# A change to a kernel

A Trainium2 kernel in raw Bass. Each change is traced through the code before it is run; then its result is given, and at the end why.

## The inputs

From the reference program:

~~~python
D_MODEL = 1024
BATCH = 1
SEQ = 256
DEPTH = 2
N_META = 16
PREFIX = 128
BLOCK_Q = 128
N_EVEN = (DEPTH + 1) // 2
N_ODD = DEPTH // 2
POOL_WINDOWS = (2, 4, 8, 16)
N_POOL = len(POOL_WINDOWS)
POOL_GROUP = D_MODEL // 8
POOL_WIDTH = N_POOL * POOL_GROUP
DIFF_HEADS = 4
DIFF_QK_DIM = D_MODEL // 16
DIFF_V_DIM = 2 * DIFF_QK_DIM
DIFF_QK_WIDTH = DIFF_HEADS * 2 * DIFF_QK_DIM
DIFF_WIDTH = DIFF_HEADS * DIFF_V_DIM
EVEN_IN = POOL_WIDTH + 2 * DIFF_QK_WIDTH + DIFF_WIDTH
EVEN_MIX = POOL_WIDTH + DIFF_WIDTH
GLA_HEADS = 4
GLA_DK = D_MODEL // 2 // GLA_HEADS
GLA_DV = D_MODEL // GLA_HEADS
GLA_RANK = 16
GLA_TAU = 16.0
GLA_CHUNK = 64
ODD_IN = 2 * GLA_HEADS * GLA_DK + 2 * GLA_HEADS * GLA_DV + GLA_RANK
N_EXPERTS = 16
N_GROUPS = 4
EXPERTS_PER_GROUP = N_EXPERTS // N_GROUPS
TOP_K = 2
D_EXPERT = 512
ALPHA = (2.0 * DEPTH) ** 0.25
BETA = (8.0 * DEPTH) ** -0.25
kernel_name = 'hybrid_pool_diffattn_gla_groupmoe_deepnorm'
_drawn_inputs = setup_inputs
def setup_inputs(seed: int = 0) -> dict:
    key = jax.random.key(seed)
    ks = jax.random.split(key, 32)
    def nrm(i, shape, scale):
        return jax.random.normal(ks[i], shape, jnp.float32) * scale
    ne, no = N_EVEN, N_ODD
    return {
        'x': nrm(0, (BATCH, SEQ, D_MODEL), 1.0),
        'meta': nrm(1, (N_META, D_MODEL), 1.0),
        'even_w_in': nrm(2, (ne, D_MODEL, EVEN_IN), D_MODEL ** -0.5),
        'pool_w': nrm(3, (ne, N_POOL, POOL_GROUP, POOL_GROUP), POOL_GROUP ** -0.5),
        'pool_scale': 1.0 + nrm(4, (ne, POOL_WIDTH), 0.02),
        'diff_lq1': nrm(5, (ne, DIFF_QK_DIM), 0.1),
        'diff_lk1': nrm(6, (ne, DIFF_QK_DIM), 0.1),
        'diff_lq2': nrm(7, (ne, DIFF_QK_DIM), 0.1),
        'diff_lk2': nrm(8, (ne, DIFF_QK_DIM), 0.1),
        'diff_subln': 1.0 + nrm(9, (ne, DIFF_V_DIM), 0.02),
        'even_w_out': nrm(10, (ne, EVEN_MIX, D_MODEL), EVEN_MIX ** -0.5 * BETA),
        'odd_w_in': nrm(11, (no, D_MODEL, ODD_IN), D_MODEL ** -0.5),
        'gla_gate_w2': nrm(12, (no, GLA_RANK, GLA_HEADS * GLA_DK), GLA_RANK ** -0.5),
        'gla_gate_b': nrm(13, (no, GLA_HEADS * GLA_DK), 0.1),
        'gla_head_norm': 1.0 + nrm(14, (no, GLA_DV), 0.02),
        'odd_w_out': nrm(15, (no, GLA_HEADS * GLA_DV, D_MODEL), (GLA_HEADS * GLA_DV) ** -0.5 * BETA),
        'ln_mix_g': 1.0 + nrm(16, (DEPTH, D_MODEL), 0.02),
        'ln_mix_b': nrm(17, (DEPTH, D_MODEL), 0.02),
        'ln_ffn_g': 1.0 + nrm(18, (DEPTH, D_MODEL), 0.02),
        'ln_ffn_b': nrm(19, (DEPTH, D_MODEL), 0.02),
        'router_w': nrm(20, (D_MODEL, N_EXPERTS), D_MODEL ** -0.5),
        'router_bias': nrm(21, (N_EXPERTS,), 0.01),
        'moe_w_gate': nrm(22, (DEPTH, N_EXPERTS, D_MODEL, D_EXPERT), D_MODEL ** -0.5),
        'moe_w_up': nrm(23, (DEPTH, N_EXPERTS, D_MODEL, D_EXPERT), D_MODEL ** -0.5),
        'moe_w_down': nrm(24, (DEPTH, N_EXPERTS, D_EXPERT, D_MODEL), D_EXPERT ** -0.5 * BETA),
    }
def setup_inputs(seed=0):
    import zlib
    import numpy as np
    out = dict(_drawn_inputs(seed))
    spreads = {}
    factors = {'pool_scale': 2.916,
     'diff_lq1': 8.0,
     'diff_lq2': 2.821,
     'diff_lk2': 4.288,
     'diff_subln': 3.346,
     'gla_gate_b': 5.823,
     'gla_head_norm': 8.0}
    for name, (base, spread) in spreads.items():
        noise = np.random.default_rng([zlib.crc32(name.encode()), seed]).standard_normal(out[name].shape)
        drawn = base * np.exp(spread * noise) if base else spread * noise
        out[name] = __import__('jax').numpy.asarray(drawn.astype(out[name].dtype))
    for name, factor in factors.items():
        out[name] = (out[name] * factor).astype(out[name].dtype)
    return out
~~~

## The kernel

This version passes the check below. Parts that the changes do not touch are left out, as marked.

~~~python
import math
from contextlib import ExitStack
import concourse.bass as bass
from concourse import mybir
F32 = mybir.dt.float32
BF16 = mybir.dt.bfloat16
I32 = mybir.dt.int32
ALU = mybir.AluOpType
ACT = mybir.ActivationFunctionType
AX = mybir.AxisListType
P = 128
D = 1024
KC = D // P
SEQ = 256
N_META = 16
T = N_META + SEQ
C0 = (N_META, N_META + P, 0)
ROWS = (P, P, N_META)
HEADS = 4
WINDOWS = (2, 4, 8, 16)
QK_DIM = 64
ATT_SCALE = QK_DIM ** -0.5
SLOPES = [2.0 ** (-8.0 * (h + 1) / HEADS) for h in range(HEADS)]
LAMBDA_INIT = 0.8 - 0.6 * math.exp(0.0)
NEG = -1e30
GLA_DV = D // HEADS
GLA_SCALE = float(P) ** -0.5
GLA_TAU = 16.0
GLA_RANK = 16
LEVELS = (64, 32, 16, 8, 4, 2, 1)
DEPTH = 2
ALPHA = (2.0 * DEPTH) ** 0.25
E = 16
GRP = 4
NG = E // GRP
SLOTS = 64
CAP = SLOTS
NR = 6
UNIT = 4096
GROUP_UNITS = 3 * GRP
BASE_MOE = (6, 6 + NG * GROUP_UNITS + 8)
BASE_ODD = BASE_MOE[0] + NG * GROUP_UNITS
def hybrid_trunk(nc, x, meta, even_w_in, pool_w, pool_scale, diff_lq1, diff_lk1, diff_lq2, diff_lk2,
                 diff_subln, even_w_out, odd_w_in, gla_gate_w2, gla_gate_b, gla_head_norm, odd_w_out,
                 ln_mix_g, ln_mix_b, ln_ffn_g, ln_ffn_b, router_w, router_bias,
                 moe_w_gate, moe_w_up, moe_w_down, out):
    with ExitStack() as ctx:
        def sb(name, shape, dt=F32):
            return ctx.enter_context(nc.sbuf_tensor(name, shape, dt))
        def sem(name):
            return ctx.enter_context(nc.semaphore(name))
        def per_layer(name):
            return [sem(f"{name}{layer}") for layer in range(DEPTH)]
        bank = ctx.enter_context(nc.psum_tensor("bank", [P, 8, 512], F32))
        ring = sb("ring", [P, NR, UNIT])
        htok = sb("htok", [P, 3, D])
        hT = sb("hT", [P, KC, T])
        gain = sb("gain", [P, 2, D])
        ident = sb("ident", [P, P])
        ones_bf = sb("ones_bf", [P, P], BF16)
        before_bf = sb("before_bf", [P, P], BF16)
        dist = sb("dist", [P, 3, T])
        iota_slot = sb("iota_slot", [P, SLOTS])
        iota_e = sb("iota_e", [P, E])
        iota_i = sb("iota_i", [P, T], I32)
        row_i = sb("row_i", [P, P], I32)
        level_mask = sb("level_mask", [P, len(LEVELS) + 1, P], I32)
        small = sb("small", [P, 32])
        rw = sb("rw", [P, KC, E])
        rbias = sb("rbias", [P, E])
        sub_b = sb("sub_b", [P, P])
        stats = sb("stats", [P, 3, 2, 6])
        mv = sb("mv", [P, 3, 2])
        rstd = sb("rstd", [P, 3, 1])
        nbias = sb("nbias", [P, 3, 1])
        lgT = sb("lgT", [E, T])
        lg = sb("lg", [P, 3, E])
        pr = sb("pr", [P, 3, E])
        sel = sb("sel", [P, 3, E])
        hi = sb("hi", [P, 3, 4, 2])
        lo = sb("lo", [P, 3, 4, 2])
        gs = sb("gs", [P, 3, 4])
        g2 = sb("g2", [P, 3, 4])
        r1 = sb("r1", [P, 3, 1])
        r2 = sb("r2", [P, 3, 1])
        t1 = sb("t1", [P, 3, E])
        t2 = sb("t2", [P, 3, E])
        picked = sb("picked", [P, 3, E])
        picked_bf = sb("picked_bf", [P, 3, E], BF16)
        weight = sb("weight", [P, 3, E])
        late_w = sb("late_w", [P, 3, E])
        slot_of = sb("slot_of", [P, 3, E])
        over = sb("over", [P, 2])
        over_i = sb("over_i", [P, 1], I32)
        SCR = 16000
        scratch = sb("scratch", [P, SCR])
        class Cut:
            def __init__(self):
                self.at = 0
            def __call__(self, *shape):
                n = 1
                for s in shape:
                    n *= s
                v = scratch[:, self.at:self.at + n]
                self.at += n
                assert self.at <= SCR, self.at
                if len(shape) == 2:
                    v = v.rearrange("p (a b) -> p a b", b=shape[1])
                if len(shape) == 3:
                    v = v.rearrange("p (a b c) -> p a b c", b=shape[1], c=shape[2])
                return v
        cut = Cut()
        PADW = N_META + T
        zpool = cut(4, PADW)
        poolA = cut(4, PADW)
        poolB = cut(4, PADW)
        pcount = cut(4, N_META)
        zq = cut(4, T)
        zk = cut(4, T)
        v0 = cut(3, 512)
        yT = cut(8, T)
        s_sb = cut(8, T).rearrange("p (b m) k -> p b m k", b=2)
        pd = cut(2, T)
        pT = cut(2, 3, P)
        o_tok = cut(3, 512)
        pw_sb = cut(4, P)
        sq0 = cut(P)
        lam_v = cut(4, QK_DIM)
        lam_t = cut(2, QK_DIM)
        ss0 = cut(12)
        mx = cut(6, 4)
        sums = cut(6, 4)
        rs = cut(6, 4)
        rstd0 = cut(12)
        cut = Cut()
        qT = cut(4, SEQ)
        kT = cut(4, T)
        bT = cut(4, T)
        la = cut(4, T)
        vt = cut(3, D)
        rt = cut(2, D)
        dec = cut(4, SEQ)
        ql = cut(4, SEQ)
        kl = cut(4, SEQ)
        att = cut(8, P)
        att01 = cut(4, P)
        ss1 = cut(8)
        rstd1 = cut(8)
        glr = cut(T)
        hn_b = cut(GLA_DV)
        g2w = cut(512)
        gb_sb = cut(4)
        glw = cut(KC, GLA_RANK)
        at = Cut()
        og = at(2, D)
        at.at = 1024 + 1088
        attM = at(4, SEQ)
        at.at = 1024 + 3 * 1088 + 3 * D + 2 * D
        ogT = at(8, SEQ)
        cut = Cut()
        yacc = cut(3, D)
        xg = cut(KC, GRP * SLOTS)
        onehot = cut(3, GRP * SLOTS)
        whot = cut(3, GRP * SLOTS)
        act_sb = cut(2, 512)
        actT = cut(4, P)
        o_sb = cut(D)
        whotT = cut(2, T)
        ymeta = cut(SEQ)
        late_act = cut(T)
        meta_row = scratch[:, cut.at:cut.at + D]
        late_g = cut(KC, P)
        late_u = cut(KC, P)
        late_d = cut(D)
        eps_ln, eps_rms, lam1, lam2, nlam, one = (small[:, i:i + 1] for i in range(6))
        ring_in = [sem(f"ring_in{i}") for i in range(NR)]
        x_in, meta_in, par_in, par1_in, gain_in = (sem(n) for n in ("x_in", "meta_in", "par_in", "par1_in", "gain_in"))
        dve_c, act_c, pool_c = sem("dve_c"), sem("act_c"), sem("pool_c")
        const_ok, lvl_ok = sem("const_ok"), sem("lvl_ok")
        hT_pe, hT_act = sem("hT_pe"), sem("hT_act")
        h_ready = sem("h_ready")
        pj0_pe, pj0_dve, pj0_act = sem("pj0_pe"), sem("pj0_dve"), sem("pj0_act")
        pj1_pe, pj1_dve, pj1_act = sem("pj1_pe"), sem("pj1_dve"), sem("pj1_act")
        out0, out1 = (pj0_dve, pj0_act), (pj1_dve, pj1_act)
        pooled, poolmm, poolev = sem("pooled"), sem("poolmm"), sem("poolev")
        lam_e, lam_s = sem("lam_e"), sem("lam_s")
        at_s, at_b, at_m, at_e, at_pd = sem("at_s"), sem("at_b"), sem("at_m"), sem("at_e"), sem("at_pd")
        at_t, at_te, at_o, at_oe = sem("at_t"), sem("at_te"), sem("at_o"), sem("at_oe")
        o_ss, o_rs, o_n = sem("o_ss"), sem("o_rs"), sem("o_n")
        yt_pe, yt_dve, yt_act = sem("yt_pe"), sem("yt_dve"), sem("yt_act")
        mix_pe, mix_dve = sem("mix_pe"), sem("mix_dve")
        var_ok, sd_ok, nb_ok, xn_ok, xg_ok = (sem(n) for n in ("var_ok", "sd_ok", "nb_ok", "xn_ok", "xg_ok"))
        ym_zero, ym_out = sem("ym_zero"), sem("ym_out")
        lgt_pe, lgt_ev, lg_pe, lg_ev = sem("lgt_pe"), sem("lgt_ev"), sem("lg_pe"), sem("lg_ev")
        lg_max, lg_exp, pick_ok, pos_pe, route_ok = (sem(n) for n in ("lg_max", "lg_exp", "pick_ok", "pos_pe", "route_ok"))
        slot_ok, flag_ok = sem("slot_ok"), sem("flag_ok")
        yinit = sem("yinit")
        s_ready, sw_ready = per_layer("s_ready"), per_layer("sw_ready")
        gth_pe, gth_ev = per_layer("gth_pe"), per_layer("gth_ev")
        gate_pe, up_pe, silu_ok, act_ok = per_layer("gate_pe"), per_layer("up_pe"), per_layer("silu_ok"), per_layer("act_ok")
        t_pe, t_ev, w_pe, w_ev = per_layer("t_pe"), per_layer("t_ev"), per_layer("w_pe"), per_layer("w_ev")
        d_pe, d_ev, sc_pe, sc_ev = per_layer("d_pe"), per_layer("d_ev"), per_layer("sc_pe"), per_layer("sc_ev")
        gla_ga, gla_ab, gla_e, gla_ln, gla_b = (sem(n) for n in ("gla_ga", "gla_ab", "gla_e", "gla_ln", "gla_b"))
        lv_d, lv_e, lv_q, lv_k, lv_pe, lv_ev, lv_act = (sem(n) for n in ("lv_d", "lv_e", "lv_q", "lv_k", "lv_pe", "lv_ev", "lv_act"))
        go_pe, go_ev, rg_s, rg_ok, ogt_ok, ogt_pe, ogt_ev = (sem(n) for n in (
            "go_pe", "go_ev", "rg_s", "rg_ok", "ogt_ok", "ogt_pe", "ogt_ev"))
        stored = sem("stored")
        late_in = per_layer("late_in")
        lt_g, lt_u, lt_s, lt_m, lt_pe, lt_ev = (per_layer(n) for n in ("lt_g", "lt_u", "lt_s", "lt_m", "lt_pe", "lt_ev"))
        block = ctx.enter_context(nc.Block())
        def in_unit(w, n):
            return w[0][:, 512 * n:512 * (n + 1)].rearrange("(kc p) n -> p kc n", p=P)
        def unit(n):
            return ring[:, n % NR, :].rearrange("p (kc n) -> p kc n", kc=KC)
        def arrived(eng, n):
            eng.wait_ge(ring_in[n % NR], 16 * (n // NR + 1))
        J0 = ([("Q", h, "da"[h % 2]) for h in range(4)] + [("K", h, "da"[h % 2]) for h in range(4)]
              + [("V", tt, "a") for tt in (2, 0, 1)] + [("U", g, "a") for g in (3, 2, 1, 0)])
        J1 = ([("G", 0, "d")] + [("A", h, "g") for h in range(4)] + [("Q", h, "da"[h % 2]) for h in range(4)]
              + [("K", h, "da"[h % 2]) for h in range(4)] + [("V", (n, tt), "da"[tt]) for n in range(2) for tt in range(2)]
              + [("M", 0, "a")] + [("R", (n, tt), "da"[tt]) for n in range(2) for tt in range(2)])
        NV = 13
        def job_out(eng, jobs, sems, n):
            by = jobs[n][2]
            sem_of = {"d": sems[0], "a": sems[1], "g": gla_ga}[by]
            eng.wait_ge(sem_of, len([m for m in range(n + 1) if jobs[m][2] == by]))
        def meta_quarters(pe, dst, src, w):
            for kc in range(KC):
                for q in range(4):
                    wq = w(kc, q)
                    mm = pe.matmul(dst[32 * q:32 * q + N_META, 0:wq.shape[-1]], src[:, kc, 0:N_META], wq,
                                   start=(kc == 0), stop=(kc == KC - 1), skip_group_check=True)
            return mm
        def halves(v, w):
            return v.rearrange("p h (m t) -> p h m t", t=2 * w)
        def key_factors(eng, lv):
            w = LEVELS[lv]
            eng.wait_ge(lv_e, lv + 1)
            if lv == 0:
                job_out(eng, J1, out1, 11)
                job_out(eng, J1, out1, 12)
                eng.wait_ge(lv_k, 1)
            else:
                eng.wait_ge(lv_pe, 2 * lv)
            eng.tensor_tensor(halves(kl, w)[:, :, :, 0:w], halves(kT[:, :, N_META:T], w)[:, :, :, 0:w],
                              halves(dec, w)[:, :, :, 0:w], ALU.mult).then_inc(lv_k, 1)
        STEPS = [(0, 0), (0, 1), (1, 0), (1, 1), (2, 0), (2, 1)]
        KEYS = ([2, 0], [2, 0, 1], [2])
        FFN_ORDER = (0, 2, 1)
        TURN_BANK = (6, 0, 2)
        def scatter_order(layer, last):
            if last:
                return [(0, 0), (0, 1)] + [(2, 2)] * (layer == 0) + [(1, 0), (1, 1)]
            return [(0, 0), (1, 0), (0, 1), (1, 1)] + [(2, 2)] * (layer == 0)
        def late(eng, layer):
            L = layer
            tiles = ((2, 0, 1), (0, 1))[layer]
            nt = len(tiles)
            c = 0 if layer == 0 else N_META
            eng.wait_ge(flag_ok, layer + 1)
            flag = eng.value_load(over_i[0:1, 0:1], min_val=0, max_val=1)
            with eng.If(flag > 0):
                if eng is nc.vector:
                    dve_prime = nc.vector.memset(small[:, 31:32], 0.0)
                    dve_prime.then_inc(lt_ev[L], 1)
                with eng.Fori(0, E) as e:
                    for fc in range(4):
                        (late_pe if eng is nc.tensor else late_act_part if eng is nc.scalar else late_dve)(eng, L, tiles, nt, c, e, fc)
                if eng is nc.vector:
                    nc.vector.wait_ge(lt_ev[L], 1 + 8 * nt * E)
        def late_pe(pe, L, tiles, nt, c, e, fc):
            pe.wait_ge(gth_ev[L], 4)
            pe.wait_ge(late_in[L], e * 192 + 48 * (fc + 1))
            pe.wait_ge(lt_ev[L], e * (8 * nt) + (2 * nt * fc + 1))
            for b, (w, done) in enumerate(((late_g, lt_g), (late_u, lt_u))):
                for kc in range(KC):
                    mm = pe.matmul(bank[:, b, c:T], w[:, kc, :], hT[:, kc, c:T], start=(kc == 0), stop=(kc == KC - 1))
                mm.then_inc(done[L], 1)
            pe.wait_ge(lt_m[L], e * 4 + fc + 1)
            for i, tt in enumerate(tiles):
                for n in range(2):
                    pe.matmul(bank[0:ROWS[tt], 2 + 2 * i + n, :], late_act[:, C0[tt]:C0[tt] + ROWS[tt]],
                              late_d[:, 512 * n:512 * (n + 1)], start=True, stop=True).then_inc(lt_pe[L], 1)
        def late_act_part(act, L, tiles, nt, c, e, fc):
            act.wait_ge(lt_ev[L], e * (8 * nt) + (2 * nt * fc + 1))
            cols = slice(P * fc, P * (fc + 1))
            for dst, w in ((late_g, moe_w_gate), (late_u, moe_w_up)):
                act.dma_start(dst, w[L][bass.ds(e, 1)].rearrange("e (kc p) n -> p (e kc) n", p=P)[:, :, cols]).then_inc(late_in[L], 16)
            act.dma_start(late_d, moe_w_down[L][bass.ds(e, 1)].rearrange("e (fc p) n -> p (e fc) n", p=P)[:, fc, :]).then_inc(late_in[L], 16)
            act.wait_ge(lt_g[L], e * 4 + fc + 1)
            act.activation(late_act[:, c:T], bank[:, 0, c:T], ACT.Silu).then_inc(lt_s[L], 1)
        def late_dve(dve, L, tiles, nt, c, e, fc):
            dve.wait_ge(lt_s[L], e * 4 + fc + 1)
            dve.wait_ge(lt_u[L], e * 4 + fc + 1)
            dve.tensor_tensor(late_act[:, c:T], late_act[:, c:T], bank[:, 1, c:T], ALU.mult).then_inc(lt_m[L], 1)
            for i, tt in enumerate(tiles):
                for n in range(2):
                    r = ROWS[tt]
                    dve.wait_ge(lt_pe[L], e * (8 * nt) + (2 * nt * fc + 2 * i + n + 1))
                    y = yacc[0:r, tt, 512 * n:512 * (n + 1)]
                    dve.scalar_tensor_tensor(y, bank[0:r, 2 + 2 * i + n, :], late_w[0:r, tt, bass.ds(e, 1)], y,
                                             ALU.mult, ALU.add).then_inc(lt_ev[L], 1)
        def exponents(dve, lv, link):
            if lv <= len(LEVELS):
                w = (LEVELS + (P,))[lv] if lv else LEVELS[0]
                if lv == len(LEVELS):
                    w = P
                b = halves(bT[:, :, N_META:T], w)
                m = SEQ // (2 * w)
                end = b[:, :, :, w - 1:w].to_broadcast([P, HEADS, m, w])
                link(dve.tensor_tensor(halves(dec, w)[:, :, :, 0:w], end, b[:, :, :, 0:w], ALU.subtract))
                dve.tensor_tensor(halves(dec, w)[:, :, :, w:2 * w], b[:, :, :, w:2 * w], end, ALU.subtract).then_inc(lv_d, 1)
            else:
                end = bT[:, :, N_META - 1:N_META]
                dve.tensor_tensor(la[:, :, 0:N_META], end.to_broadcast([P, HEADS, N_META]), bT[:, :, 0:N_META],
                                  ALU.subtract).then_inc(gla_b, 1)
                dve.tensor_tensor(dec, bT[:, :, N_META:T], end.to_broadcast([P, HEADS, SEQ]), ALU.subtract).then_inc(lv_d, 1)
        def attend(dve, lv):
            for tt in range(2):
                dve.wait_ge(lv_pe, 2 * lv + tt + 1)
                if lv:
                    dve.wait_ge(lv_ev, 2 * lv + tt - 1)
                dve.copy_predicated(att[:, HEADS * tt:HEADS * (tt + 1), :],
                                    level_mask[:, lv, :].unsqueeze(1).to_broadcast([P, HEADS, P]),
                                    bank[:, 2 * (lv % 2) + tt, :].rearrange("p (h t) -> p h t", h=HEADS)).then_inc(lv_ev, 1)
        @block.sync
        def _(sp):
            def used(n):
                if n < 6:
                    return [(pj0_pe, 4), (pj0_pe, 8), (pj0_pe, 11), (pj0_pe, 15), (mix_pe, 5), (mix_pe, 5)][n]
                m = n - BASE_ODD
                if m < 0:
                    return used_expert(0, NG - 1, m + GROUP_UNITS)
                return [(pj1_pe, 9), (pj1_pe, 13), (pj1_pe, 18), (pj1_pe, 18), (pj1_pe, 20), (pj1_pe, 22),
                        (mix_pe, 9), (mix_pe, 9)][m]
            def used_expert(layer, g, i):
                if i < 8:
                    return (gate_pe, up_pe)[i // 2 % 2][layer], g * 2 + (i // 4 + 1)
                return d_pe[layer], g * 4 + 2 * (i // 2 - 3)
            def load(n, src):
                if n >= NR:
                    sp.wait_ge(*used(n - NR))
                sp.dma_start(unit(n), src).then_inc(ring_in[n % NR], 16)
            def experts(layer):
                base = BASE_MOE[layer]
                def group(g):
                    order = [(k, e) for pair in (0, 2) for k in "gu" for e in (pair, pair + 1)] + [("d", e) for e in range(GRP)]
                    for i, (kind, e) in enumerate(order):
                        w = {"g": moe_w_gate, "u": moe_w_up, "d": moe_w_down}[kind]
                        kc = 4 if kind == "d" else KC
                        src = w[layer][bass.ds(g * GRP + e, 1)].rearrange("e (kc p) n -> p (e kc) n", p=P)
                        dst = ring[:, (base + i) % NR, :].rearrange("p (kc n) -> p kc n", kc=kc)
                        if i >= NR:
                            sp.wait_ge(*used_expert(layer, g, i - NR))
                        elif isinstance(g, int):
                            sp.wait_ge(*used(base + i - NR))
                        else:
                            sp.wait_ge(*used_expert(layer, g - 1, i - NR + GROUP_UNITS))
                        sp.dma_start(dst, src).then_inc(ring_in[(base + i) % NR], 16)
                group(0)
                with sp.Fori(1, NG) as g:
                    group(g)
            sp.dma_start(htok[0:N_META, 2, :], meta[:, :]).then_inc(meta_in, 16)
            for tt in range(2):
                sp.dma_start(htok[:, tt, :], x[0, P * tt:P * (tt + 1), :]).then_inc(x_in, 16)
            for n, block_of_w in enumerate((1, 2, 3, 0)):
                load(n, in_unit(even_w_in, block_of_w))
            for n in range(2):
                load(4 + n, in_unit(even_w_out, n))
            experts(0)
            for n in range(6):
                load(BASE_ODD + n, in_unit(odd_w_in, n))
            for n in range(2):
                load(BASE_ODD + 6 + n, in_unit(odd_w_out, n))
            experts(1)
            for tt in range(2):
                sp.wait_ge(h_ready, 3 + 3 + 2 + tt + 1)
                sp.dma_start(out[0, P * tt:P * (tt + 1), :], htok[:, tt, :]).then_inc(stored, 16)
            sp.wait_ge(stored, 32)
        @block.gpsimd
        def _(pool):
            count = [0]
            def link(ins):
                count[0] += 1
                ins.then_inc(pool_c, 1)
                pool.wait_ge(pool_c, count[0])
            def load_gain(k):
                g, b = ((ln_mix_g, ln_mix_b), (ln_ffn_g, ln_ffn_b))[k % 2]
                if k:
                    pool.wait_ge(h_ready, (0, 3, 6, 8)[k])
                pool.dma_start(gain[:, 0, :], g[k // 2].partition_broadcast(P)).then_inc(gain_in, 16)
                pool.dma_start(gain[:, 1, :], b[k // 2].partition_broadcast(P)).then_inc(gain_in, 16)
            def norm_shift(k, tiles):
                for i, tt in enumerate(tiles):
                    r = ROWS[tt]
                    pool.wait_ge(xg_ok, (0, 3, 6, 8)[k] + i + 1)
                    pool.tensor_tensor(htok[0:r, tt, :], htok[0:r, tt, :], gain[0:r, 1, :], ALU.add).then_inc(h_ready, 1)
            link(pool.memset(ident[:, :], 0.0))
            pool.affine_select(out=ident[:, :], in_=ident[:, :], compare_op=ALU.not_equal, fill=1.0, base=0,
                               pattern=[[-1, P]], channel_multiplier=1).then_inc(const_ok, 1)
            pool.memset(ones_bf[:, :], 1.0).then_inc(const_ok, 1)
            link(pool.memset(before_bf[:, :], 1.0))
            pool.affine_select(out=before_bf[:, :], in_=before_bf[:, :], compare_op=ALU.is_ge, fill=0.0, base=-1,
                               pattern=[[1, P]], channel_multiplier=-1).then_inc(const_ok, 1)
            pool.iota(iota_slot[:, :], pattern=[[1, SLOTS]], base=0, channel_multiplier=0,
                      allow_small_or_imprecise_dtypes=True).then_inc(const_ok, 1)
            pool.iota(iota_e[:, :], pattern=[[-1, E]], base=E, channel_multiplier=0,
                      allow_small_or_imprecise_dtypes=True).then_inc(const_ok, 1)
            link(pool.memset(zpool[:, :, 0:N_META], 0.0))
            link(pool.memset(poolA[:, :, 0:N_META], 0.0))
            pool.memset(poolB[:, :, 0:N_META], 0.0).then_inc(const_ok, 1)
            for tt in range(3):
                link(pool.iota(dist[:, tt, :], pattern=[[1, T]], base=-C0[tt], channel_multiplier=-1,
                               allow_small_or_imprecise_dtypes=True))
                pool.affine_select(out=dist[:, tt, :], in_=dist[:, tt, :], compare_op=ALU.is_ge, fill=NEG, base=C0[tt],
                                   pattern=[[-1, T]], channel_multiplier=1).then_inc(const_ok, 1)
                if tt == 1:
                    load_gain(0)
            for g, w in enumerate(WINDOWS):
                link(pool.iota(pcount[:, g, :], pattern=[[1, N_META]], base=1, channel_multiplier=0,
                               allow_small_or_imprecise_dtypes=True))
                pool.tensor_scalar(pcount[:, g, :], pcount[:, g, :], float(w), None, ALU.min).then_inc(const_ok, 1)
            pool.iota(iota_i[:, 0:P], pattern=[[1, P]], base=0, channel_multiplier=0).then_inc(const_ok, 1)
            pool.iota(row_i[:, :], pattern=[[0, P]], base=0, channel_multiplier=1).then_inc(const_ok, 1)
            pool.wait_ge(lam_s, 4)
            for i, g in enumerate((3, 2, 1, 0)):
                job_out(pool, J0, out0, 11 + i)
                src = zpool
                for k in range(g + 1):
                    dst = (poolA, poolB)[k % 2]
                    link(pool.tensor_tensor(dst[:, g, N_META:PADW], src[:, g, N_META:PADW],
                                            src[:, g, N_META - 2 ** k:PADW - 2 ** k], ALU.add))
                    src = dst
                link(pool.tensor_scalar(src[:, g, 2 * N_META:PADW], src[:, g, 2 * N_META:PADW], 1.0 / WINDOWS[g], None, ALU.mult))
                link(pool.tensor_tensor(src[:, g, N_META:2 * N_META], src[:, g, N_META:2 * N_META], pcount[:, g, :], ALU.mult))
                pool.tensor_tensor(src[:, g, N_META:PADW], src[:, g, N_META:PADW], zpool[:, g, N_META:PADW],
                                   ALU.subtract).then_inc(pooled, 1)
            norm_shift(0, (2, 0, 1))
            load_gain(1)
            norm_shift(1, (0, 2, 1))
            load_gain(2)
            pool.wait_ge(h_ready, 6)
            pool.dma_start(glw, odd_w_in[0][:, 3072:3072 + GLA_RANK].rearrange("(kc p) n -> p kc n", p=P)).then_inc(par1_in, 16)
            pool.dma_start(g2w[0:GLA_RANK, :], gla_gate_w2[0]).then_inc(par1_in, 16)
            pool.dma_start(gb_sb, gla_gate_b[0].rearrange("(h k) -> k h", k=P),
                           allow_slow_non_contiguous=True).then_inc(par1_in, 16)
            pool.dma_start(hn_b, gla_head_norm[0].partition_broadcast(P)).then_inc(par1_in, 16)
            for lv in range(len(LEVELS)):
                key_factors(pool, lv)
            pool.wait_ge(rg_s, 2)
            for tt in range(2):
                pool.tensor_tensor(rt[:, tt, :].rearrange("p (h v) -> p h v", h=HEADS),
                                   rt[:, tt, :].rearrange("p (h v) -> p h v", h=HEADS),
                                   hn_b.unsqueeze(1).to_broadcast([P, HEADS, GLA_DV]), ALU.mult).then_inc(rg_ok, 1)
            norm_shift(2, (0, 1))
            load_gain(3)
            norm_shift(3, (0, 1))
        @block.tensor
        def _(pe):
            def turn_tile(k, i, tt):
                if k == 0:
                    pe.wait_ge(meta_in if tt == 2 else x_in, 16 if tt == 2 else 32)
                    if i == 0:
                        pe.wait_ge(const_ok, 1)
                else:
                    pe.wait_ge(h_ready, {1: 0, 2: 3, 3: 6}[k] + i + 1)
                for kc in range(KC):
                    c = P * (kc % 4)
                    mm = pe.transpose(bank[:, TURN_BANK[i] + kc // 4, c:c + ROWS[tt]],
                                      htok[0:ROWS[tt], tt, P * kc:P * (kc + 1)], ident[0:ROWS[tt], 0:ROWS[tt]])
                mm.then_inc(hT_pe, 1)
            def hT_out(k, i):
                pe.wait_ge(hT_act, 3 * k + i + 1)
            def by_token(dst, src, cols, rows, w, used=None):
                for kc in range(KC):
                    mm = pe.matmul(dst, src[:, kc, cols:cols + rows], w[:, kc, :], start=(kc == 0), stop=(kc == KC - 1))
                return mm
            def by_channel(dst, w, src, kcs=KC):
                for kc in range(kcs):
                    mm = pe.matmul(dst, w(kc), src(kc), start=(kc == 0), stop=(kc == kcs - 1))
                return mm
            def mix_out(src, first_unit, tiles, base_col, kcs):
                for tt in tiles:
                    for n in range(2):
                        u = unit(first_unit + n)
                        for kc in kcs:
                            mm = pe.matmul(bank[:, 2 * tt + n, :], src[:, kc, C0[tt] - base_col:C0[tt] - base_col + P], u[:, kc, :],
                                           start=(kc == 0), stop=(kc == KC - 1), skip_group_check=True)
                        if kcs[-1] == KC - 1:
                            mm.then_inc(mix_pe, 1)
# ... lines 491 to 518 left out
            def experts(layer, tiles):
                base = BASE_MOE[layer]
                nt = len(tiles)
                ns = len(scatter_order(layer, False))
                L = layer
                def gather(g_next):
                    pe.wait_ge(s_ready[L], nt * (g_next + 1))
                    for f in range(4):
                        if f >= 2:
                            pe.wait_ge(gth_ev[L], 4 * g_next + f - 1)
                        for half in range(2):
                            kc = 2 * f + half
                            for i, tt in enumerate(tiles):
                                mm = pe.matmul(bank[:, 4 + f % 2, 256 * half:256 * (half + 1)],
                                               htok[0:ROWS[tt], tt, P * kc:P * (kc + 1)], onehot[0:ROWS[tt], tt, :],
                                               start=(i == 0), stop=(i == nt - 1))
                        mm.then_inc(gth_pe[L], 1)
                def ring_wait(g, i):
                    n = base + i
                    pe.wait_ge(ring_in[n % NR], g * (16 * GROUP_UNITS // NR) + 16 * (n // NR + 1))
                def down_unit(i):
                    return ring[:, (base + i) % NR, :].rearrange("p (fc n) -> p fc n", fc=4)
                def group(g, last):
                    for p in range(2):
                        if p == 0:
                            pe.wait_ge(gth_ev[L], g * 4 + 4)
                        for k in range(2):
                            for e in range(2):
                                ring_wait(g, 4 * p + 2 * k + e)
                            for kc in range(KC):
                                for e in range(2):
                                    s0 = SLOTS * (2 * p + e)
                                    mm = pe.matmul(bank[SLOTS * e:SLOTS * (e + 1), 2 * p + k, :], xg[:, kc, s0:s0 + SLOTS],
                                                   unit(base + 4 * p + 2 * k + e)[:, kc, :],
                                                   start=(kc == 0), stop=(kc == KC - 1))
                            mm.then_inc((gate_pe, up_pe)[k][L], 1)
                    def turn_pair(p):
                        pe.wait_ge(act_ok[L], g * 2 + p + 1)
                        for fc in range(4):
                            mm = pe.transpose(bank[:, 2 * p, P * fc:P * (fc + 1)], act_sb[:, p, P * fc:P * (fc + 1)], ident[:, :])
                        mm.then_inc(t_pe[L], 1)
                        pe.wait_ge(sw_ready[L], g * nt + nt)
                        for tt in sorted(tiles):
                            mm = pe.transpose(bank[:, 2 * p + 1, C0[tt]:C0[tt] + ROWS[tt]],
                                              whot[0:ROWS[tt], tt, P * p:P * (p + 1)], ident[0:ROWS[tt], 0:ROWS[tt]])
                        mm.then_inc(w_pe[L], 1)
                    def down(p):
                        pe.wait_ge(t_ev[L], g * 2 + p + 1)
                        for e in range(2):
                            ring_wait(g, 8 + 2 * p + e)
                        for n in range(2):
                            for fc in range(4):
                                for e in range(2):
                                    mm = pe.matmul(bank[SLOTS * e:SLOTS * (e + 1), 6 + n, :], actT[:, fc, SLOTS * e:SLOTS * (e + 1)],
                                                   down_unit(8 + 2 * p + e)[:, fc, 512 * n:512 * (n + 1)],
                                                   start=(fc == 0), stop=(fc == 3))
                            mm.then_inc(d_pe[L], 1)
# ... lines 576 to 594 left out
                    turn_pair(0)
                    if not last:
                        gather(g + 1)
                    down(0)
# ... lines 599 to 791 left out
        def _(act):
            count = [0]
            def link(ins):
                count[0] += 1
                ins.then_inc(act_c, 1)
                act.wait_ge(act_c, count[0])
# ... lines 798 to 805 left out
            def turn_tile(k, i, tt):
                act.wait_ge(hT_pe, 3 * k + i + 1)
                b = TURN_BANK[i]
                act.copy(hT[:, :, C0[tt]:C0[tt] + ROWS[tt]],
                         bank[:, b:b + 2, :].rearrange("p b (c t) -> p (b c) t", c=4)[:, :, 0:ROWS[tt]]).then_inc(hT_act, 1)
            def norm_tile(k, i, tt):
                n = (0, 3, 6, 8)[k] + i + 1
                r = ROWS[tt]
                act.wait_ge(var_ok, n)
                act.activation(rstd[0:r, tt, :], mv[0:r, tt, 1:2], ACT.Sqrt, bias=eps_ln[0:r, :]).then_inc(sd_ok, 1)
                act.wait_ge(nb_ok, n)
                act.activation(htok[0:r, tt, :], (htok if k % 2 == 0 else yacc)[0:r, tt, :], ACT.Identity,
                               bias=nbias[0:r, tt, :], scale=rstd[0:r, tt, :]).then_inc(xn_ok, 1)
# ... lines 819 to 835 left out
            def experts(layer, tiles):
                L = layer
                def gather_out(g):
                    for f in range(4):
                        act.wait_ge(gth_pe[L], g * 4 + f + 1)
                        act.copy(xg[:, 2 * f:2 * f + 2, :],
                                 bank[:, 4 + f % 2, :].rearrange("p (a b) -> p a b", a=2)).then_inc(gth_ev[L], 1)
                def group(g, last):
                    for p in range(2):
                        act.wait_ge(gate_pe[L], g * 2 + p + 1)
                        act.activation(act_sb[:, p, :], bank[:, 2 * p, :], ACT.Silu).then_inc(silu_ok[L], 1)
                    for p in range(2):
                        act.wait_ge(t_pe[L], g * 2 + p + 1)
                        act.copy(actT, bank[:, 2 * p, :].rearrange("p (a b) -> p a b", a=4)).then_inc(t_ev[L], 1)
                        if p == 0 and not last:
                            gather_out(g + 1)
                        for n in range(2):
                            act.wait_ge(d_pe[L], g * 4 + 2 * p + n + 1)
                            act.copy(o_sb[:, 512 * n:512 * (n + 1)], bank[:, 6 + n, :]).then_inc(d_ev[L], 1)
# ... lines 855 to 877 left out
            def exps(i):
                tt, hp = STEPS[i]
                r, nk = ROWS[tt], C0[tt] + ROWS[tt]
                act.wait_ge(at_m, i + 1)
                for j in range(4):
                    sv = s_sb[0:r, i % 2, j, 0:nk]
                    act.activation(sv, sv, ACT.Exp, bias=mx[0:r, i, j:j + 1], scale=ATT_SCALE,
                                   accum_out=sums[0:r, i, j:j + 1]).then_inc(at_e, 1)
            def probs_copy(i):
                tt, hp = STEPS[i]
                rows = ROWS[tt]
                act.wait_ge(at_t, i + 1)
                n = (1, 2, 0)[tt]
                if n:
                    link(act.copy(pT[:, :, 0:n, :], bank[:, 4:6, 0:P * n].rearrange("p b (a c) -> p b a c", c=P)))
                act.copy(pT[0:N_META, :, 2, 0:rows], bank[0:N_META, 4:6, 2 * P:2 * P + rows]).then_inc(at_te, 1)
# ... lines 894 to 989 left out
            norm_tile(3, 1, 1)
        @block.vector
        def _(dve):
            count = [0]
            def link(ins):
                count[0] += 1
                ins.then_inc(dve_c, 1)
                dve.wait_ge(dve_c, count[0])
# ... lines 998 to 1011 left out
            def mix_tile(done, tt):
                if tt == 2:
                    dve.wait_ge(mix_pe, done + 1)
                    for q in range(4):
                        c = slice(SEQ * q, SEQ * (q + 1))
                        link(dve.scalar_tensor_tensor(htok[0:N_META, 2, c], htok[0:N_META, 2, c], ALPHA,
                                                      bank[32 * q:32 * q + N_META, 4, 0:SEQ], ALU.mult, ALU.add))
                    return
                for n in range(2):
                    dve.wait_ge(mix_pe, done + n + 1)
                    c = slice(512 * n, 512 * (n + 1))
                    link(dve.scalar_tensor_tensor(htok[:, tt, c], htok[:, tt, c], ALPHA, bank[:, 2 * tt + n, :], ALU.mult, ALU.add))
            def router(layer, tiles):
                nt = len(tiles)
                a = slice(0, nt)
                dve.wait_ge(lg_pe, layer + 1)
                if nt == 3:
                    link(dve.tensor_copy(lg[0:N_META, 2, :], bank[0:N_META, 7, 2 * E:3 * E]))
                link(dve.tensor_copy(lg[:, 0:2, :], bank[:, 7, 0:2 * E].rearrange("p (t e) -> p t e", t=2)))
                link(dve.tensor_reduce(r1[:, a, :], lg[:, a, :], AX.X, ALU.max))
                dve.tensor_tensor(lg[:, a, :], lg[:, a, :], r1[:, a, :].to_broadcast([P, nt, E]), ALU.subtract).then_inc(lg_max, 1)
                dve.wait_ge(lg_exp, layer + 1)
                link(dve.tensor_reduce(r1[:, a, :], pr[:, a, :], AX.X, ALU.add))
                link(dve.reciprocal(r1[:, a, :], r1[:, a, :]))
                link(dve.tensor_tensor(pr[:, a, :], pr[:, a, :], r1[:, a, :].to_broadcast([P, nt, E]), ALU.mult))
                link(dve.tensor_tensor(sel[:, a, :], pr[:, a, :], rbias[:, :].unsqueeze(1).to_broadcast([P, nt, E]), ALU.add))
                s4 = sel[:, a, :].rearrange("p t (g c b) -> p (t g) c b", c=2, b=2)
                hv = hi[:, a, :, :].rearrange("p t g c -> p (t g) c")
# ... lines 1040 to 1049 left out
                def first_max(scores, n, hot, tmp):
                    link(dve.tensor_reduce(r1[:, a, :], scores, AX.X, ALU.max))
                    link(dve.tensor_tensor(tmp, scores, r1[:, a, :].to_broadcast([P, nt, n]), ALU.is_equal))
                    link(dve.tensor_tensor(tmp, tmp, iota_e[:, 0:n].unsqueeze(1).to_broadcast([P, nt, n]), ALU.mult))
                    link(dve.tensor_reduce(r2[:, a, :], tmp, AX.X, ALU.max))
                    link(dve.tensor_tensor(hot, tmp, r2[:, a, :].to_broadcast([P, nt, n]), ALU.is_equal))
                first_max(gs[:, a, :], 4, g2[:, a, :], gs[:, a, :])
                link(dve.tensor_scalar(g2[:, a, :], g2[:, a, :], 1.0, -NEG, ALU.subtract, ALU.mult))
                sg = sel[:, a, :].rearrange("p t (g c) -> p t g c", g=4)
                link(dve.tensor_tensor(sg, sg, g2[:, a, :].unsqueeze(3).to_broadcast([P, nt, 4, 4]), ALU.add))
                first_max(sel[:, a, :], E, picked[:, a, :], t1[:, a, :])
                link(dve.tensor_scalar(t2[:, a, :], picked[:, a, :], 2 * NEG, None, ALU.mult))
# ... lines 1062 to 1067 left out
                link(dve.reciprocal(r1[:, a, :], r1[:, a, :]))
                link(dve.tensor_tensor(weight[:, a, :], weight[:, a, :], r1[:, a, :].to_broadcast([P, nt, E]), ALU.mult))
                dve.wait_ge(pos_pe, layer + 1)
                for tt in tiles:
                    r = ROWS[tt]
                    link(dve.tensor_copy(t1[0:r, tt, :], bank[0:r, 5, E * tt:E * tt + E]))
                link(dve.tensor_reduce(over[:, 0:1], bank[:, 5, 3 * E:4 * E], AX.X, ALU.max))
                link(dve.tensor_scalar(over[:, 1:2], over[:, 0:1], float(CAP), None, ALU.is_gt))
                dve.tensor_copy(over_i[:, :], over[:, 1:2]).then_inc(flag_ok, 1)
                link(dve.tensor_scalar(t2[:, a, :], t1[:, a, :], float(CAP), None, ALU.is_lt))
                link(dve.tensor_tensor(t2[:, a, :], t2[:, a, :], picked[:, a, :], ALU.mult))
                link(dve.tensor_scalar(t1[:, a, :], t1[:, a, :], 1.0, None, ALU.add))
# ... lines 1080 to 1084 left out
            def experts(layer, tiles):
                L = layer
                nt = len(tiles)
                ns = len(scatter_order(L, False))
                def build(g):
                    for tt in tiles:
                        r = ROWS[tt]
                        at = slot_of[0:r, tt, bass.ds(g * GRP, GRP)] if not isinstance(g, int) else slot_of[0:r, tt, g * GRP:(g + 1) * GRP]
                        dve.tensor_tensor(onehot[0:r, tt, :].rearrange("p (e s) -> p e s", e=GRP),
                                          iota_slot[0:r, :].unsqueeze(1).to_broadcast([r, GRP, SLOTS]),
                                          at.unsqueeze(2).to_broadcast([r, GRP, SLOTS]), ALU.is_equal).then_inc(s_ready[L], 1)
                def group(g, last):
                    dve.wait_ge(s_ready[L], g * nt + nt)
                    for tt in tiles:
                        r = ROWS[tt]
                        wt = weight[0:r, tt, bass.ds(g * GRP, GRP)] if not isinstance(g, int) else weight[0:r, tt, g * GRP:(g + 1) * GRP]
                        dve.tensor_tensor(whot[0:r, tt, :].rearrange("p (e s) -> p e s", e=GRP),
                                          onehot[0:r, tt, :].rearrange("p (e s) -> p e s", e=GRP),
                                          wt.unsqueeze(2).to_broadcast([r, GRP, SLOTS]), ALU.mult).then_inc(sw_ready[L], 1)
                    if not last:
                        dve.wait_ge(sw_ready[L], g * nt + nt)
                        dve.wait_ge(gth_pe[L], g * 4 + 4)
                        build(g + 1)
# ... lines 1108 to 1111 left out
                    for p in range(2):
                        dve.wait_ge(w_pe[L], g * 2 + p + 1)
                        c = 0 if nt == 3 else N_META
                        dve.tensor_copy(whotT[:, p, c:T], bank[:, 2 * p + 1, c:T]).then_inc(w_ev[L], 1)
                    for p in range(2):
# ... lines 1117 to 1135 left out
            def level_masks():
                ge, xf = rt[:, 0, 0:P], rt[:, 0, P:2 * P]
                link(dve.tensor_tensor(ge, iota_i[:, 0:P], row_i[:, :], ALU.is_ge))
                link(dve.tensor_tensor(row_i[:, :], row_i[:, :], iota_i[:, 0:P], ALU.bitwise_xor))
                link(dve.tensor_scalar(xf, row_i[:, :], -4096.0, None, ALU.add))
                link(dve.tensor_tensor(xf, xf, ge, ALU.mult))
                link(dve.tensor_scalar(row_i[:, :], xf, 4096.0, None, ALU.add))
                for lv, w in enumerate(LEVELS):
                    link(dve.tensor_scalar(level_mask[:, lv, :], row_i[:, :], w.bit_length() - 1, None, ALU.logical_shift_right))
                    link(dve.tensor_scalar(level_mask[:, lv, :], level_mask[:, lv, :], 1.0, None, ALU.is_equal))
                link(dve.tensor_scalar(level_mask[:, len(LEVELS), :], row_i[:, :], 0.0, None, ALU.is_equal))
# ... lines 1147 to 1160 left out
            def biased(i):
                tt, hp = STEPS[i]
                r, nk = ROWS[tt], C0[tt] + ROWS[tt]
                dve.wait_ge(at_s, i + 1)
                for j in range(2):
                    dve.scalar_tensor_tensor(s_sb[0:r, i % 2, 2 * j:2 * j + 2, 0:nk],
                                             dist[0:r, tt, 0:nk].unsqueeze(1).to_broadcast([r, 2, nk]),
                                             SLOPES[2 * hp + j] / ATT_SCALE,
                                             bank[0:r, 2 * j:2 * j + 2, 0:nk], ALU.mult, ALU.add).then_inc(at_b, 1)
                dve.wait_ge(at_b, 2 * i + 2)
                link(dve.tensor_reduce(mx[0:r, i, :], s_sb[0:r, i % 2, :, 0:nk], AX.X, ALU.max))
                dve.tensor_scalar(mx[0:r, i, :], mx[0:r, i, :], -ATT_SCALE, None, ALU.mult).then_inc(at_m, 1)
# ... lines 1173 to 1328 left out
_INS = ['x', 'meta', 'even_w_in', 'pool_w', 'pool_scale', 'diff_lq1', 'diff_lk1', 'diff_lq2', 'diff_lk2',
# ... lines 1330 to 1332 left out
def kernel(**inputs):
# ... lines 1334 to 1339 left out
    for name in _INS:
        a = _np.ascontiguousarray(inputs[name])
        arrays[f"in_{name}_dram"] = a
        args.append(nc.dram_tensor(f"in_{name}_dram", a.shape, _mybir.dt.from_np(a.dtype), kind="ExternalInput").ap())
    out = nc.dram_tensor("out_0_dram", (1, SEQ, D), _mybir.dt.float32, kind="ExternalOutput").ap()
# ... lines 1345 to 1348 left out
~~~

## The check

Each version is built for the chip and then run in the instruction-level simulator with its race detector on. The run must end, and the outputs must be finite and agree with the reference within bounds. A version can fail by a data race, a semaphore race, a deadlock, NaN or inf, wrong values, a read of memory that it has not written, or a refusal by the build. The simulator fills memory that was never written with NaN and refuses most reads of bytes that still belong to an earlier tile.

## Change 1, to the kernel above

~~~diff
--- before.py
+++ after.py
@@ -34,7 +34,7 @@
 GRP = 4
 NG = E // GRP
 SLOTS = 64
-CAP = SLOTS
+CAP = 32
 NR = 6
 UNIT = 4096
 GROUP_UNITS = 3 * GRP
@@ -266,8 +266,8 @@
                 with eng.Fori(0, E) as e:
                     for fc in range(4):
                         (late_pe if eng is nc.tensor else late_act_part if eng is nc.scalar else late_dve)(eng, L, tiles, nt, c, e, fc)
-                if eng is nc.vector:
-                    nc.vector.wait_ge(lt_ev[L], 1 + 8 * nt * E)
+                if eng is not nc.scalar:
+                    eng.wait_ge(lt_ev[L], 1 + 8 * nt * E)
         def late_pe(pe, L, tiles, nt, c, e, fc):
             pe.wait_ge(gth_ev[L], 4)
             pe.wait_ge(late_in[L], e * 192 + 48 * (fc + 1))
~~~

### Trace

1. Hunks, in order.
 - Hunk 1: `CAP` goes from `SLOTS` (64) to 32. `SLOTS` stays 64, so `onehot`, `whot` and `xg` keep their shapes. Printed uses of `CAP` are the `is_gt` that makes the flag and the `is_lt` on `t1`.
 - Hunk 2: in `late`, the closing wait on `lt_ev[L]` at `1 + 8 * nt * E` now applies to every caller except scalar, so tensor gains it.

2. Does the flag turn on? `over[:, 0:1]` is the maximum of `bank[:, 5, 3E:4E]`, apparently per-expert counts. Layer 0 has 272 tokens × 2 picks = 544 over 16 experts, average 34, so some expert exceeds 32 on any data. Layer 1 averages 32, so only perfect balance avoids the flag. The `If` body runs in layer 0 surely and in layer 1 almost surely, and must be correct itself.

3. Do slots stay consistent? `t2 = (t1 < 32) * picked` keeps positions 0..31, all inside `iota_slot` 0..63. Unused slots match no token and gather zeros. The `slot_of` and `late_w` writers are in left-out router lines. With `late_w` as the remainder, every pick counts once.

4. `lt_ev` counts, layer 0, nt=3. The prime gives 1. Each fc adds 6, each expert 24.
 - e=0, fc=0: PE and ACT wait 1. fc=1: wait 7.
 - e=7, fc=2: wait 7·24+12+1 = 181; earlier increments are 1+168+12 = 181.
 - e=15, fc=3: wait 360+18+1 = 379; the last step brings 385 = 1+8·3·16.
 Layer 1, nt=2: 1+8·2·16 = 257. The new PE wait is reachable. DVE's final increments need only `lt_pe`, issued by PE before that wait, so there is no cycle.

5. Can `late_in` be met by the wrong DMAs? Three DMAs give 48. PE waits `e*192 + 48*(fc+1)`; the last is 3072 = 64·48. ACT issues the next trio only after `lt_ev` shows the previous step finished, and that step needed the full count. Each wait covers complete transfers, the whole trio in flight.

6. Banks within a step. Gate and up write banks 0 and 1, columns c:T, at most 272 of 512. Down writes banks 2..7 for nt=3. ACT reads bank 0, and DVE reads bank 1 after `lt_s` and `lt_u`. PE starts down after `lt_m`. The next gate waits for all six evacuations. For the first step, `pe.wait_ge(gth_ev[L], 4)` frees banks 4 and 5, and the router's printed reads of banks 5 and 7 are linked before the prime.

7. Banks after the loop. The next group writes banks 0..3, while DVE could still be reading banks 2..7 of expert 15, fc 3. The Trainium skill's PSUM page says a matmul and a VectorE read on the same bank and quadrant collide. The new wait `eng.wait_ge(lt_ev[L], 1 + 8 * nt * E)` orders exactly this. For ACT, late reads bank 0 before `lt_s`, and `lt_s` precedes `lt_m` and `lt_ev`; its later bank reads wait `gate_pe`, behind PE's new wait.

8. SBUF within late. Does DVE read `yacc` back too early at the next fc? It waits `lt_s`, whose ACT instruction waited for all `lt_ev` of the previous step. `late_act` is rewritten by ACT under the same wait, after the down matmuls. `late_g`, `late_u` and `late_d` follow the same chain.

9. Overlays. Offsets: `late_act` 10016..10288, `late_g` to 11312, `late_u` to 12336, `late_d` to 13360. These cover layer 0's `s_sb`, `pT`, part of `o_tok`, and layer 1's `ql`, `kl`, `att`, `ogT`. Those readers feed the mix; DVE waits `mix_pe` in `mix_tile` before the router and the prime, and the weight DMAs wait `lt_ev >= 1`. `meta_row` shares `late_g`; its use is left out, and its name suggests the end of layer 0. `xg` at 3072..5120 is not touched.

10. Who writes `yacc` first? `yinit` is declared, but its increment, its waits and the call site of `late` are left out, so this stays open. `hT` comes from the post-mix turn. For tile 2, `late_act` columns 0..15 exist since c=0; in layer 1, c=16 and tile 2 is absent.

11. Other engines. Sync and gpsimd never call `late`, and the ring is untouched. `over_i` is rewritten in layer 1 only after `pos_pe`, behind PE's earlier load; ACT's load precedes its `lg_exp`.

12. Weighing. No printed line gives a fault. The riskiest new access is the group's matmul into banks 2 and 3 after late, closed by PE's added `lt_ev` wait. The residue is the unseen `yinit` ordering, `late_w` and the call site. The forecast is a pass.

Verdict before the run: it passes the check (chance of passing: 77 in 100).

### Result

The version passed the check.

## Why change 1 passed

A near version failed with a data race:

~~~text
PsumBankConflict: PSUM bank conflict (core 0): PE WRITE(bank) and the earlier DVE READ(bank) both use PSUM bank 2, partitions 0-31, and nothing orders them: the earlier instruction is DVE instruction #666 and engine PE is only synchronized with DVE instructions through #665.
[cut]
~~~

From that version to this one:

~~~diff
--- before.py
+++ after.py
@@ -267,6 +267,6 @@
                     for fc in range(4):
                         (late_pe if eng is nc.tensor else late_act_part if eng is nc.scalar else late_dve)(eng, L, tiles, nt, c, e, fc)
-                if eng is nc.vector:
-                    nc.vector.wait_ge(lt_ev[L], 1 + 8 * nt * E)
+                if eng is not nc.scalar:
+                    eng.wait_ge(lt_ev[L], 1 + 8 * nt * E)
         def late_pe(pe, L, tiles, nt, c, e, fc):
             pe.wait_ge(gth_ev[L], 4)
~~~

`CAP` = 32 turns the late branch on. Layer 0 has 272 · 2 = 544 picks over 16 experts, average 34, so the maximum count passes `is_gt` against 32.

The weakest place is the exit from `late`. The last `late_dve` step ends with reads of banks 2 to 7 in layer 0 and 2 to 5 in layer 1, then PE goes on to `group`, whose gate and up matmuls write `bank[..., 2 * p + k, :]`, banks 0 to 3. Inside the loop the next step's `lt_ev` wait frees those banks; after fc 3 of expert 15 no next step exists. `eng.wait_ge(lt_ev[L], 1 + 8 * nt * E)` on PE closes it: 385 in layer 0, 257 in layer 1, both reached exactly.

The near version kept that wait for vector only. Its message, a PE write against DVE read #666 of bank 2 with PE synchronized through #665, fits: #665 is likely the last `late_act` multiply, which PE awaits through `lt_m`, and #666 the first `scalar_tensor_tensor` on bank 2. PE's write is likely the group's bank 2 gate matmul. The deciding rule, that the two accesses must be ordered, stands in the message and in the Trainium skill's PSUM page. ACT needs no such wait: its later reads of gate results follow PE through `gate_pe`.

On a chip. No chip run of this version is shown, and a pass in the simulator leaves that open.

The trace in hindsight. The forecast was right. Step 7 decided it, naming the exposed banks and the new wait, as the near run's bank 2 message confirms. Recounted: 7, 181, 379, 385 and 257 for `lt_ev`, 3072 for `late_in`, and the offsets 10016 to 13360 hold. Step 9's overlay list is incomplete: the range also crosses layer 0's `pd` (11584 to 12128) and layer 1's `dec` (9408 to 10432). Steps 3, 9, 10 and 11 leaned on left-out lines: `late_w`, the use of `meta_row`, `yinit`, the call site, and the place of ACT's `lg_exp`. The simulator pass settles these for this input only; step 2's meaning of the counts in bank 5 was also inferred.

To carry over. When a change makes a rarely taken branch run, check the last iteration's PSUM reads against the first writes after the branch, since, where the next iteration's wait frees the banks, the last iteration has no such wait after it. The writing engine itself must be ordered after those final reads, here by its own wait for the final count.
